# A change to a kernel

A Trainium2 kernel in Tile for eight cores. Each change is traced through the code before it is run; then its result is given, and at the end why.

## The inputs

From the reference program:

~~~python
D_MODEL = 1024
BATCH = 1
SEQ = 1024
DEPTH = 1
CHUNK = 64
D_MIX = D_MODEL
D_HGRN = D_MIX // 2
D_CONV = D_MIX - D_HGRN
HGRN_HEAD_DIM = 128
HGRN_HEADS = D_HGRN // HGRN_HEAD_DIM
CONV_WIDTH = 3
CONV_GROUPS = 8
EPS = 1e-6
IN_COLS = 4 * D_HGRN + 4 * D_CONV
kernel_name = "hgrn2_shortconv_parallel_hybrid"
_drawn_inputs = setup_float32
def setup_float32(seed: int = 0) -> dict:
    key = jax.random.key(0)
    ks = jax.random.split(key, 9)
    f32 = jnp.float32
    x = jax.random.normal(ks[0], (BATCH, SEQ, D_MODEL), f32)
    norm_gain = 1.0 + 0.02 * jax.random.normal(ks[1], (DEPTH, D_MODEL), f32)
    w_in = jax.random.normal(ks[2], (DEPTH, D_MODEL, IN_COLS), f32) * D_MODEL ** -0.5
    lb_logits = 1.0 + 0.1 * jax.random.normal(ks[3], (DEPTH + 1, D_HGRN), f32)
    conv_w = jax.random.normal(ks[4], (DEPTH, CONV_WIDTH, D_CONV), f32) * CONV_WIDTH ** -0.5
    hgrn_norm_gain = 1.0 + 0.02 * jax.random.normal(ks[5], (DEPTH, D_HGRN), f32)
    conv_norm_gain = 1.0 + 0.02 * jax.random.normal(ks[6], (DEPTH, D_CONV), f32)
    w_out = jax.random.normal(ks[7], (DEPTH, D_MIX, D_MODEL), f32) * D_MIX ** -0.5
    final_norm_gain = 1.0 + 0.02 * jax.random.normal(ks[8], (D_MODEL,), f32)
    return {"x": x, "norm_gain": norm_gain, "w_in": w_in, "lb_logits": lb_logits,
            "conv_w": conv_w, "hgrn_norm_gain": hgrn_norm_gain,
            "conv_norm_gain": conv_norm_gain, "w_out": w_out,
            "final_norm_gain": final_norm_gain}
def setup_float32(seed=0):
    import zlib
    import numpy as np
    out = dict(_drawn_inputs(seed))
    spreads = {}
    factors = {}
    for name, (base, spread) in spreads.items():
        noise = np.random.default_rng([zlib.crc32(name.encode()), seed]).standard_normal(out[name].shape)
        drawn = base * np.exp(spread * noise) if base else spread * noise
        out[name] = __import__('jax').numpy.asarray(drawn.astype(out[name].dtype))
    for name, factor in factors.items():
        out[name] = (out[name] * factor).astype(out[name].dtype)
    return out
def setup_inputs():
    return {k: jnp.asarray(v).astype(jnp.bfloat16) for k, v in setup_float32(0).items()}
~~~

## The kernel

This version passes the check below.

~~~python
import ml_dtypes
import numpy as np
import concourse.bass as bass
import concourse.tile as tile
from concourse import mybir
from concourse.kernels.custom_comms.operand import DstId, remote_transfer
from concourse.libnrt import (
    TRN2_NUM_CORES_PER_NODE,
    PhysicalAddress,
    get_dma_mask_from_physical,
    logical_to_physical_core_id,
)
NODE = TRN2_NUM_CORES_PER_NODE
FP = mybir.dt.float32
BF = mybir.dt.bfloat16
ACT = mybir.ActivationFunctionType
ALU = mybir.AluOpType
P = 128
T = 512
EPS = 1e-6
def input_shard_spec():
    heads = ("core_b", "hbm")
    return {
        "x": (None, "core_a", None),
        "lb_logits": (None, heads),
        "conv_w": (None, None, heads),
        "hgrn_norm_gain": (None, heads),
        "conv_norm_gain": (None, heads),
    }
def _peer(node, lg, rank):
    src = logical_to_physical_core_id(lg, node, trn_type="TRN2")
    dst = logical_to_physical_core_id(lg - lg % 8 + rank, node, trn_type="TRN2")
    pa = PhysicalAddress.from_phys(dst)
    return DstId(rid=pa.rid, pnc=pa.pnc), get_dma_mask_from_physical(src, dst)
def _pick(mask, taken, n):
    free = [e for e in range(16) if (mask & ~taken) >> e & 1][:n]
    assert len(free) == n
    return sum(1 << e for e in free)
def kernel(tc: tile.TileContext, ins: dict, outs: list) -> None:
    nc = tc.nc
    x = ins["x"][0]
    w_in = ins["w_in"][0]
    w_out = ins["w_out"][0]
    out = outs[0][0]
    eye = np.eye(P, dtype=np.float32)
    s = np.arange(P)
    tri = (s[:, None] % 64 <= s[None, :64]).astype(np.float32)
    blk = (s[:, None] // 64 == s[None, :] // 64).astype(np.float32) / 64.0
    ctab = nc.inline_tensor(np.concatenate([eye, tri, blk], axis=1).astype(ml_dtypes.bfloat16), name="ctab")
    with (
        tc.sbuf_pool(name="sb", bufs=1) as sb,
        tc.psum_pool(name="ps", bufs=8) as ps,
    ):
        def bank(shape, dt=FP, name="bank"):
            return ps.tile(shape, dt, name=name, tag="bank")
        E = mybir.EngineType
        ms = tc.manual_schedule(engines={E.Activation, E.PE, E.DVE, E.Pool})
        ms.__enter__()
        nc.scalar.preload_act_table_set("silu_and_others")
        xt = []
        h_t = nc.tensor.partition_id() % 4
        for m in range(4):
            xm = sb.tile([P, 1024], BF, name=f"x{m}")
            nc.sync.dma_start(out=xm[:], in_=x[m * P : (m + 1) * P, :])
            xt.append(xm)
        rows = sb.tile([16, P], BF, name="rows")
        cst = sb.tile([P, 320], BF, name="cst")
        warm = sb.tile([P, T], BF, name="warm")
        nc.vector.memset(rows[:], 0.0)
        nc.vector.memset(warm[:], 0.0)
        nc.scalar.dma_start(out=cst[:], in_=ctab[:, :])
        nc.scalar.dma_start(out=rows[0:8, :], in_=ins["norm_gain"][0].rearrange("(r c) -> r c", c=P))
        nc.scalar.dma_start(out=rows[10:12, :], in_=ins["lb_logits"][:, :])
        nc.gpsimd.dma_start(out=rows[8:9, :], in_=ins["hgrn_norm_gain"][:, :])
        nc.gpsimd.dma_start(out=rows[9:10, :], in_=ins["conv_norm_gain"][:, :])
        nc.gpsimd.dma_start(out=rows[12:15, :], in_=ins["conv_w"][0])
        ident = cst[:, 0:128]
        tri2 = cst[:, 128:192]
        blkones = cst[:, 192:320]
        pid = nc.sync.partition_id()
        h_s = pid % 4
        col = dict(q=0, f=1, i=2, za=3, u=4, b=5, c=6, zb=7)
        w_v = w_in.rearrange("(k p) c -> p k c", p=P)
        W = {g: sb.tile([P, 8, P], BF, name=f"w_{g}") for g in col}
        def load_w(g):
            nc.sync.dma_start(out=W[g][:], in_=w_v[:, :, bass.ds(h_s * P + col[g] * 512, P)])
        for g in ("f", "i", "q", "u", "c"):
            load_w(g)
        wo = sb.tile([P, 8, 1024], BF, name="wo")
        def load_wo(which):
            for n in which:
                row = ((h_g + n % 4) % 4) * P + n // 4 * 512
                nc.gpsimd.dma_start(out=wo[:, n, :], in_=w_out[bass.ds(row, P), :])
        s_in = sb.tile([P, P + 2], BF, name="s_in")
        mix_in = [sb.tile([P, 3, P], BF, name=f"mix_in{i}") for i in range(2)]
        rb = sb.tile([P, 8, 1024], BF, name="rb")
        coll = tc.collective(
            replica_groups=[list(range(8))],
            shared_outs=[s_in[:], mix_in[0][:], mix_in[1][:], rb[:]],
            sems=13,
        )
        cc = coll.__enter__()
        sem_s = cc.sems[0]
        sem_m = cc.sems[1:3]
        sem_o = [None] + list(cc.sems[3:10])
        sem_h = [None] + list(cc.sems[10:13])
        def arms():
            for arm in tc.SwitchCoreId([mybir.EngineType.Pool], n=4 * NODE):
                yield arm.node_id_4 & 1, arm.logical, arm.logical % 8
        zero = sb.tile([P, P + 2], BF, name="zero")
        nc.gpsimd.memset(zero[:], 0.0)
        ones = sb.tile([P, P], BF, name="ones")
        nc.vector.memset(ones[:], 1.0 / P)
        unit = sb.tile([P, P], BF, name="unit")
        nc.vector.memset(unit[:], 1.0)
        nhalf = sb.tile([P, 1], FP, name="nhalf")
        nc.gpsimd.memset(nhalf[:], -0.5)
        epst = sb.tile([P, 1], FP, name="epst")
        nc.vector.memset(epst[:], EPS)
        reset = sb.tile([P, 2, P], BF, name="reset")
        nc.vector.memset(reset[:], 1.0)
        nc.vector.memset(reset[:, :, 0:1], 0.0)
        sc = sb.tile([P, 4, P], BF, name="sc")
        nc.vector.memset(sc[:], 0.0)
        par = sb.tile([P, 16], FP, name="par")
        lbd = sb.tile([P, 4], FP, name="lbd")
        nfb = sb.tile([P, 1], FP, name="nfb")
        gain_a, gain_b = par[:, 8:9], par[:, 9:10]
        fa, fb = lbd[:, 2:3], lbd[:, 3:4]
        cw = par[:, 12:15]
        hT = sb.tile([P, 8, T], BF, name="hT")
        ss = sb.tile([P, 8], FP, name="ss")
        rs = sb.tile([P, 4], FP, name="rs")
        diag = [sb.tile([P, P], BF, name=f"diag{m}") for m in range(4)]
        junk = [sb.tile([P, 1024], BF, name=f"junk{m}") for m in range(4)]
        wb = bank([P, T])
        def spin(n):
            for _ in range(n):
                nc.tensor.matmul(wb[:], warm[:, 0:P], warm[:], start=True, stop=True)
        spin(3)
        def stat_act(m, cut=640):
            nc.scalar.activation(junk[m][:, 0:cut], xt[m][:, 0:cut], ACT.Square, scale=1.0 / 32, accum_out=ss[:, m : m + 1])
        def stat_dve(m, cut=640):
            nc.vector.scalar_tensor_tensor(
                junk[m][:, cut:], xt[m][:, cut:], 1.0 / 1024, xt[m][:, cut:], ALU.mult, ALU.mult, accum_out=ss[:, m + 4 : m + 5])
        def stat_end(m):
            c = ss[:, m : m + 1]
            nc.vector.tensor_scalar(c, c, ss[:, m + 4 : m + 5], EPS, ALU.add, ALU.add)
            nc.gpsimd.tensor_tensor(rs[:, m : m + 1], c, nhalf[:], ALU.pow)
        def mkdiag(m):
            nc.vector.tensor_scalar(diag[m][:], ident, rs[:, m : m + 1], None, ALU.mult)
        pp = bank([P, 16], BF)
        def trans(tp, m):
            for k in range(8):
                nc.tensor.matmul(
                    tp[k // 2][:, k % 2, (m % 2) * P : (m % 2 + 1) * P], xt[m][:, k * P : (k + 1) * P], ident, start=True, stop=True)
        def evac_dve(pair, tp, j):
            sl = slice(pair * 256, (pair + 1) * 256)
            nc.vector.tensor_tensor(
                hT[:, 2 * j : 2 * j + 2, sl], tp[j][:], par[:, 2 * j : 2 * j + 2].unsqueeze(2).to_broadcast([P, 2, 256]), ALU.mult)
        def evac_act(pair, tp, j):
            sl = slice(pair * 256, (pair + 1) * 256)
            for i in range(2):
                k = 2 * j + i
                nc.scalar.activation(hT[:, k, sl], tp[j][:, i, :], ACT.Copy, scale=par[:, k : k + 1])
        th = sb.tile([P, T], FP, name="th")
        lf = sb.tile([P, T], FP, name="lf")
        kk = sb.tile([P, T], FP, name="kk")
        b = sb.tile([P, 4, P], FP, name="b")
        be = sb.tile([P, 4, P], FP, name="be")
        enb = sb.tile([P, T], FP, name="enb")
        eb = sb.tile([P, 4, P], FP, name="eb")
        kinv = sb.tile([P, T], BF, name="kinv")
        flat = lambda ap: ap.rearrange("p a c -> p (a c)")
        rsb = sb.tile([P, T], BF, name="rsb")
        tp0 = [bank([P, 2, 256]) for _ in range(4)]
        tp1 = [bank([P, 2, 256]) for _ in range(4)]
        for m in range(2):
            stat_act(m)
            stat_dve(m)
            stat_end(m)
            trans(tp0, m)
        nc.tensor.transpose(pp[:], rows[:], cst[0:16, 0:16])
        stat_act(2)
        stat_dve(2)
        nc.vector.tensor_copy(par[:], pp[:])
        evac_dve(0, tp0, 0)
        evac_act(0, tp0, 2)
        stat_end(2)
        evac_dve(0, tp0, 1)
        evac_act(0, tp0, 3)
        trans(tp1, 2)
        trans(tp1, 3)
        evac_dve(1, tp1, 0)
        evac_act(1, tp1, 2)
        stat_dve(3, 448)
        stat_act(3, 448)
        mkdiag(0)
        mkdiag(1)
        stat_end(3)
        evac_act(1, tp1, 3)
        evac_dve(1, tp1, 1)
        h_g = nc.gpsimd.partition_id() % 4
        mkdiag(2)
        rs_ps = [bank([P, 256]) for _ in range(2)]
        f_ps = [bank([P, 256]) for _ in range(2)]
        korder = [0, 1, 4, 5, 6, 7, 2, 3]
        def proj_f(hf, ks=korder):
            for k in ks:
                nc.tensor.matmul(f_ps[hf][:], W["f"][:, k, :], hT[:, k, hf * 256 : (hf + 1) * 256], start=(k == 0), stop=(k == 3))
        def rs_rows(hf):
            for m in (2 * hf, 2 * hf + 1):
                nc.tensor.matmul(rs_ps[hf][:, (m % 2) * P : (m % 2 + 1) * P], unit[:], diag[m][:], start=True, stop=True)
        def tanh_f(hf):
            sl = slice(hf * 256, (hf + 1) * 256)
            nc.vector.tensor_tensor(th[:, sl], f_ps[hf][:], rsb[:, sl], ALU.mult)
            nc.scalar.activation(th[:, sl], th[:, sl], ACT.Tanh, scale=0.5)
        def save_rs(hf):
            nc.scalar.copy(rsb[:, hf * 256 : (hf + 1) * 256], rs_ps[hf][:])
        v_ps = bank([P, 4, P])
        def proj_v(ms_, ks=range(8)):
            for m in ms_:
                for k in ks:
                    nc.tensor.matmul(v_ps[:, m, :], hT[:, k, m * P : (m + 1) * P], W["i"][:, k, :], start=(k == 0), stop=(k == 7))
        proj_f(0)
        proj_f(1, korder[:4])
        rs_rows(0)
        proj_f(1, korder[4:])
        save_rs(0)
        mkdiag(3)
        rs_rows(1)
        save_rs(1)
        proj_v(range(4))
        tanh_f(0)
        tanh_f(1)
        nc.vector.tensor_sub(lbd[:, 0:1], par[:, 10:11], par[:, 11:12])
        nc.scalar.activation(lbd[:, 1:2], lbd[:, 0:1], ACT.Tanh, scale=0.5)
        nc.vector.tensor_scalar(lbd[:, 2:3], lbd[:, 1:2], 0.25, 0.75, ALU.mult, ALU.add)
        nc.vector.tensor_scalar(lbd[:, 3:4], lbd[:, 1:2], -0.25, 0.25, ALU.mult, ALU.add)
        nc.vector.tensor_scalar(nfb[:], fb, -1.0, None, ALU.mult)
        for g in ("b", "za", "zb"):
            load_w(g)
        xr = sb.tile([P, 1024], BF, name="xr")
        nc.sync.dma_start(out=xr[:], in_=x[bass.ds(h_s * P, P), :])
        fg = sb.tile([P, 1024], BF, name="fg")
        nc.sync.dma_start(out=fg[:], in_=ins["final_norm_gain"][None, :].to_broadcast([P, 1024]))
        hn = sb.tile([P, 8, T], BF, name="hn")
        for k in range(4):
            nc.gpsimd.tensor_tensor(hn[:, k, :], hT[:, k, :], rsb[:], ALU.mult)
        load_wo([0, 4])
        def proj_k(acc, g, ks, rhs):
            for k in ks:
                nc.tensor.matmul(acc, W[g][:, k, :], rhs(k), start=(k == 0), stop=(k == 7))
        def raw(k):
            return hT[:, k, :]
        def full(k):
            return hn[:, k, :]
        nc.scalar.preload_act_table_set("natural_log_exp_and_others")
        halves = [(slice(h * 256, (h + 1) * 256), slice(2 * h, 2 * h + 2)) for h in range(2)]
        for sl, s2 in halves:
            nc.scalar.activation(lf[:, sl], th[:, sl], ACT.Ln, bias=fa, scale=fb)
            nc.vector.tensor_scalar(kk[:, sl], th[:, sl], nfb[:], fb, ALU.mult, ALU.add)
        def norm_dve(k):
            nc.vector.tensor_tensor(hn[:, k, :], hT[:, k, :], rsb[:], ALU.mult)
        norm_dve(4)
        v = sb.tile([P, 4, P], BF, name="v")
        def save_v(ms_):
            for m in ms_:
                nc.scalar.activation(v[:, m, :], v_ps[:, m, :], ACT.Copy, scale=rs[:, m : m + 1])
        save_v(range(2))
        q_ps = bank([P, T])
        proj_k(q_ps[:], "q", range(8), raw)
        for sl, s2 in halves:
            nc.vector.tensor_tensor_scan(flat(b[:, s2, :]), flat(reset[:]), lf[:, sl], 0.0, ALU.mult, ALU.add)
            nc.vector.tensor_tensor(be[:, s2, :], b[:, s2, :], b[:, s2, 63:64].to_broadcast([P, 2, P]), ALU.subtract)
        norm_dve(5)
        for sl, s2 in halves:
            nc.scalar.activation(enb[:, sl], flat(be[:, s2, :]), ACT.Exp, scale=-1.0)
            nc.vector.tensor_mul(kinv[:, sl], kk[:, sl], enb[:, sl])
            if s2.start == 0:
                save_v([2])
        nc.scalar.activation(flat(eb[:]), flat(be[:]), ACT.Exp)
        norm_dve(6)
        norm_dve(7)
        e63 = sb.tile([P, 4], FP, name="e63")
        nc.scalar.activation(e63[:], b[:, :, 63], ACT.Exp)
        save_v([3])
        u_p = bank([P, T])
        proj_k(u_p[:], "u", range(8), raw)
        kT_ps = bank([P, 4, P], BF)
        for m in range(4):
            nc.tensor.transpose(kT_ps[:, m, :], kinv[:, m * P : (m + 1) * P], ident)
        c_p = bank([P, T])
        def proj_c(ks):
            for k in ks:
                nc.tensor.matmul(c_p[:], W["c"][:, k, :], hn[:, k, :], start=(k == 4), stop=(k == 3))
        proj_c([4, 5, 0])
        kT = sb.tile([P, 4, P], BF, name="kT")
        nc.scalar.copy(kT[:], kT_ps[:])
        us = sb.tile([P, T], BF, name="us")
        ur = sb.tile([P, T], FP, name="ur")
        nc.scalar.copy(ur[:], u_p[:])
        nc.gpsimd.tensor_tensor(us[:], ur[:], rsb[:], ALU.mult)
        ebr = sb.tile([P, T], FP, name="ebr")
        nc.vector.tensor_mul(ebr[:], flat(eb[:]), rsb[:])
        qd = sb.tile([P, 4, P], BF, name="qd")
        nc.vector.tensor_mul(flat(qd[:]), q_ps[:], ebr[:])
        G = sb.tile([P, 4], FP, name="G")
        nc.vector.tensor_mul(G[:, 0:3], eb[:, 0:3, 127], e63[:, 1:4])
        up = bank([P, 4, P])
        for m in range(4):
            nc.tensor.matmul(up[:, m, :], kT[:, m, :], v[:, m, :], start=True, stop=True)
        proj_c([1, 6, 7, 2, 3])
        X = [None]
        t0 = sb.tile([P, P], FP, name="t0")
        nc.vector.tensor_copy(t0[:], up[:, 0, :])
        tcur = t0[:]
        pf = sb.tile([P, 4], FP, name="pf")
        nc.gpsimd.tensor_copy(pf[:, 0:1], e63[:, 0:1])
        for m in range(3):
            xm = sb.tile([P, P], BF, name=f"X{m + 1}")
            tn = sb.tile([P, P], FP, name=f"t{m + 1}")
            nc.vector.scalar_tensor_tensor(tn[:], tcur, G[:, m : m + 1], up[:, m + 1, :], ALU.mult, ALU.add)
            nc.scalar.activation(xm[:], tcur, ACT.Copy, scale=G[:, m : m + 1])
            X.append(xm)
            tcur = tn[:]
            nc.gpsimd.tensor_tensor(pf[:, m + 1 : m + 2], pf[:, m : m + 1], G[:, m : m + 1], ALU.mult)
        s_end = sb.tile([P, P + 2], BF, name="s_end")
        nc.vector.tensor_mul(s_end[:, P:], c_p[:, T - 2 :], us[:, T - 2 :])
        nc.vector.tensor_scalar(s_end[:, 0:P], tcur, eb[:, 3, 127:128], None, ALU.mult)
        for node, lg, r in arms():
            dst, mask = _peer(node, lg, r ^ 4)
            cc.remote_dma_fused([remote_transfer(
                dst_ids=[dst], dma_engine_mask=_pick(mask, 0, 8), remote_sem=sem_s.sem,
                src=s_end[:] if r < 4 else zero[:], dst=s_in[:])])
        cc.wait_inc(sem_s, 8, acquire=[s_in[:]])
        sd_ps = bank([P, 4, 64])
        sf_ps = bank([64, 4, 64])
        for m in range(4):
            lo, hi = kinv[:, m * P : m * P + 64], kinv[:, m * P + 64 : (m + 1) * P]
            nc.tensor.matmul(sd_ps[0:64, m, :], lo, qd[:, m, 0:64], start=True, stop=True)
            nc.tensor.matmul(sd_ps[64:128, m, :], hi, qd[:, m, 64:], start=True, stop=True)
            nc.tensor.matmul(sf_ps[:, m, :], lo, qd[:, m, 64:], start=True, stop=True)
        nc.scalar.copy(sc[0:64, :, 64:], sf_ps[:])
        cu = sb.tile([P, T + 2], BF, name="cu")
        qf = sb.tile([P, 4, P], BF, name="qf")
        nc.gpsimd.tensor_tensor(qf[:], qd[:], pf[:].unsqueeze(2).to_broadcast([P, 4, P]), ALU.mult)
        load_wo([1, 2, 3, 5, 6, 7])
        nc.vector.tensor_mul(cu[:, 2:], c_p[:], us[:])
        y1 = sb.tile([P, T], FP, name="y1")
        nc.scalar.activation(y1[:], cu[:, 2:], ACT.Copy, scale=cw[:, 2:3])
        for lo in (0, 64):
            part = slice(lo, lo + 64)
            nc.vector.tensor_tensor(
                sc[part, :, part], sd_ps[part], tri2[part].unsqueeze(1).to_broadcast([64, 4, 64]), ALU.mult)
        y2 = sb.tile([P, T], FP, name="y2")
        y3 = sb.tile([P, T], FP, name="y3")
        def tap(i, c0, c1):
            src, dst = ((y2, y3), (y1, y2))[i]
            nc.vector.scalar_tensor_tensor(
                dst[:, c0:c1], cu[:, i + c0 : i + c1], cw[:, i : i + 1], src[:, c0:c1], ALU.mult, ALU.add)
        tap(1, 2, T)
        nc.scalar.copy(cu[:, 0:2], s_in[:, P:])
        tap(1, 0, 2)
        tap(0, 0, T)
        t_b = bank([P, 12])
        t_p = [t_b[:, 0:4].rearrange("p (a c) -> p a c", c=1), t_b[:, 4:12].rearrange("p (a c) -> p a c", c=2)]
        b_p = bank([P, T])
        proj_k(b_p[:], "b", range(6), full)
        o_ps = bank([P, T])
        for m in range(4):
            nc.tensor.matmul(o_ps[:, m * P : (m + 1) * P], v[:, m, :], sc[:, m, :], start=(m == 0), stop=False, skip_group_check=True)
        for m in range(1, 4):
            nc.tensor.matmul(o_ps[:, m * P : (m + 1) * P], X[m][:], qd[:, m, :], start=False, stop=False, skip_group_check=True)
        nc.tensor.matmul(o_ps[:], s_in[:, 0:P], flat(qf[:]), start=False, stop=True, skip_group_check=True)
        proj_k(b_p[:], "b", range(6, 8), full)
        sq_a = sb.tile([P, T], BF, name="sq_a")
        nc.scalar.activation(sq_a[:], o_ps[:], ACT.Square)
        yb = sb.tile([P, T], BF, name="yb")
        nc.vector.tensor_mul(yb[:], b_p[:], y3[:])
        sq_b = sb.tile([P, T], BF, name="sq_b")
        nc.vector.tensor_mul(sq_b[:], yb[:], yb[:])
        r_p = [bank([P, 4, P]) for _ in range(2)]
        za_p = bank([P, T])
        zb_p = [bank([P, 256]) for _ in range(2)]
        lt = [sb.tile([P, 4, g], FP, name=f"lt{g}") for g in (1, 2)]
        rt = sb.tile([P, 4, 2], BF, name="rt")
        rw = [sb.tile([P, 4, g, P // g], BF, name=f"rw{g}") for g in (1, 2)]
        og = sb.tile([P, T], FP, name="og")
        def means(ab):
            sq, col_ = ((sq_a, ones[:, 0:1]), (sq_b, blkones[:, 0:P:64]))[ab]
            for m in range(4):
                nc.tensor.matmul(t_p[ab][:, m, :], sq[:, m * P : (m + 1) * P], col_, start=True, stop=True)
            nc.scalar.activation(lt[ab][:], t_p[ab], ACT.Ln, bias=epst[:])
        def spread(ab):
            for m in range(4):
                nc.tensor.matmul(
                    r_p[ab][:, m, :], flat(rw[ab][:, m]), ident, start=(m == 0), stop=(m == 3), skip_group_check=True)
        def proj_zb(hf, ks):
            for k in ks:
                nc.tensor.matmul(
                    zb_p[hf][:], W["zb"][:, k, :], hn[:, k, hf * 256 : (hf + 1) * 256], start=(k == 0), stop=(k == 7))
        means(0)
        nc.scalar.activation(rw[0][:, :, 0, :], lt[0][:].to_broadcast([P, 4, P]), ACT.Exp, scale=-0.5)
        proj_k(za_p[:], "za", range(4), full)
        spread(0)
        nc.scalar.activation(og[:], o_ps[:], ACT.Copy, scale=gain_a)
        means(1)
        nc.scalar.activation(rt[:], lt[1][:], ACT.Exp, scale=-0.5)
        nc.scalar.preload_act_table_set("silu_and_others")
        cols = [slice(n * 256, (n + 1) * 256) for n in range(4)]
        acc = [o_ps[:, cols[0]], b_p[:, cols[0]], r_p[0][:, 0:2, :].rearrange("p a c -> p (a c)")]
        def residual(n):
            nc.vector.tensor_copy(acc[n], xr[:, cols[n]])
        residual(1)
        residual(0)
        nc.vector.tensor_copy(rw[1][:], rt[:].unsqueeze(3).to_broadcast([P, 4, 2, 64]))
        proj_k(za_p[:], "za", range(4, 8), full)
        proj_zb(0, range(2))
        spread(1)
        proj_zb(0, range(2, 8))
        proj_zb(1, range(8))
        on = [sb.tile([P, T], BF, name=f"on{ab}") for ab in range(2)]
        sz_b = sb.tile([P, T], BF, name="sz_b")
        mix = [sb.tile([P, T], BF, name=f"mix{h}") for h in range(2)]
        def send_mix(ab):
            for node, lg, r in arms():
                tr, taken = [], 0
                for slot in range(3):
                    j = (r - slot - 1) % 4
                    dst, mask = _peer(node, lg, (r & 4) + j)
                    m = _pick(mask, taken, 4)
                    taken |= m
                    tr.append(remote_transfer(
                        dst_ids=[dst], dma_engine_mask=m, remote_sem=sem_m[ab].sem,
                        src=mix[ab][:, j * P : (j + 1) * P], dst=mix_in[ab][:, slot, :]))
                cc.remote_dma_fused(tr)
        nc.vector.tensor_mul(on[0][:], og[:], flat(r_p[0][:]))
        residual(2)
        sz_a = sb.tile([P, T], BF, name="sz_a")
        for hf in range(2):
            sl = slice(hf * 256, (hf + 1) * 256)
            nc.scalar.activation(sz_a[:, sl], za_p[:, sl], ACT.Silu)
            nc.vector.tensor_mul(mix[0][:, sl], on[0][:, sl], sz_a[:, sl])
        nc.vector.scalar_tensor_tensor(on[1][:], yb[:], gain_b, flat(r_p[1][:]), ALU.mult, ALU.mult)
        send_mix(0)
        for hf in range(2):
            sl = slice(hf * 256, (hf + 1) * 256)
            nc.scalar.activation(sz_b[:, sl], zb_p[hf][:], ACT.Silu)
            nc.vector.tensor_mul(mix[1][:, sl], on[1][:, sl], sz_b[:, sl])
        send_mix(1)
        nc.scalar.preload_act_table_set("natural_log_exp_and_others")
        pid_a = nc.scalar.partition_id()
        for ab in range(2):
            cc.wait_inc(sem_m[ab], 12, acquire=[mix_in[ab][:]])
        y = sb.tile([P, 1024], BF, name="y")
        yss = sb.tile([P, 9], FP, name="yss")
        yj = sb.tile([P, 1024], BF, name="yj")
        yo = sb.tile([P, 1024], BF, name="yo")
        acc.append(bank([P, 256])[:])
        nc.tensor.matmul(acc[3], ident, xr[:, cols[3]], start=True, stop=False, skip_group_check=True)
        for ab in range(2):
            for a, c in zip(acc, cols):
                nc.tensor.matmul(a, mix[ab][:, bass.ds(h_t * P, P)], wo[:, 4 * ab, c], start=False, stop=False, skip_group_check=True)
        for a, c in zip(acc, cols):
            for h in range(3):
                nc.tensor.matmul(a, mix_in[0][:, h, :], wo[:, 1 + h, c], start=False, stop=False, skip_group_check=True)
        for n, (a, c) in enumerate(zip(acc, cols)):
            for h in range(3):
                nc.tensor.matmul(a, mix_in[1][:, h, :], wo[:, 5 + h, c], start=False, stop=(h == 2), skip_group_check=True)
            nc.scalar.activation(yj[:, c], a, ACT.Square, accum_out=yss[:, n : n + 1])
        def gain(n):
            nc.vector.tensor_tensor(y[:, cols[n]], acc[n], fg[:, cols[n]], ALU.mult)
        gain(0)
        nc.vector.tensor_scalar(yss[:, 4:5], yss[:, 0:1], 1.0 / 1024, EPS, ALU.mult, ALU.add)
        gain(1)
        for n in (1, 2):
            nc.vector.scalar_tensor_tensor(yss[:, 4 + n : 5 + n], yss[:, n : n + 1], 1.0 / 1024, yss[:, 3 + n : 4 + n], ALU.mult, ALU.add)
        gain(2)
        gain(3)
        nc.scalar.activation(yss[:, 7:8], yss[:, 3:4], ACT.Ln, scale=1.0 / 1024, bias=yss[:, 6:7])
        nc.scalar.activation(yss[:, 8:9], yss[:, 7:8], ACT.Exp, scale=-0.5)
        lr = [slice(0, 512), slice(512, 1024)]
        for c in lr:
            nc.vector.tensor_scalar(yo[:, c], y[:, c], yss[:, 8:9], None, ALU.mult)
        ms.__exit__(None, None, None)
        via = {6: 3, 7: 5}
        back = {3: 6, 5: 7}
        for node, lg, r in arms():
            if r == 0:
                for k in (1, 2, 3):
                    for c, sem in zip(lr, (sem_h[k], sem_o[k])):
                        cc.wait_inc(sem, 16, acquire=[rb[:, k, c]])
                for k in range(4, 8):
                    cc.wait_inc(sem_o[k], 16 if k == 6 else 8, acquire=[rb[:, k, :]])
            else:
                def send(to, n, src, slot, sem):
                    dst, mask = _peer(node, lg, to)
                    cc.remote_dma_fused([remote_transfer(
                        dst_ids=[dst], dma_engine_mask=_pick(mask, 0, n), remote_sem=sem.sem, src=src, dst=slot)])
                if r < 4:
                    for c, sem in zip(lr, (sem_h[r], sem_o[r])):
                        send(0, 16, yo[:, c], rb[:, r, c], sem)
                else:
                    send(via.get(r, 0), 16 if r == 7 else 8, yo[:], rb[:, r, :], sem_o[r])
                if r in back:
                    k = back[r]
                    cc.wait_inc(sem_o[k], 8 if r == 3 else 16, acquire=[rb[:, k, :]])
                    send(0, 16 if r == 3 else 8, rb[:, k, :], rb[:, k, :], sem_o[k])
        coll.__exit__(None, None, None)
        def store(eng, idx, k, c, src):
            eng.dma_start(out=out[k * P : (k + 1) * P, c], in_=src, cond=(idx == 0))
        full_row = slice(0, 1024)
        sp, act = (nc.sync, pid), (nc.scalar, pid_a)
        store(*sp, 0, lr[0], yo[:, lr[0]])
        store(*act, 0, lr[1], yo[:, lr[1]])
        for q, k, n in ((sp, 1, 0), (act, 1, 1), (sp, 2, 0), (act, 3, 0), (sp, 4, 2), (act, 2, 1), (sp, 3, 1), (act, 5, 2), (sp, 6, 2), (act, 7, 2)):
            c = (lr + [full_row])[n]
            store(*q, k, c, rb[:, k, c])
~~~

## The check

Each version is built for the chip and then run in the instruction-level simulator with its race detector on. The run must end, and the outputs must be finite and agree with the reference within bounds. A version can fail by a data race, a semaphore race, a deadlock, NaN or inf, wrong values, a read of memory that it has not written, or a refusal by the build. The simulator fills memory that was never written with NaN and refuses most reads of bytes that still belong to an earlier tile. Tile gives a tile its slot at its first write; tiles of one tag take their slots in the order in which the code first writes them, while other ready work may be reordered; a deadlock over slots is found when the kernel is built.

## Change 1, to the kernel above

~~~diff
--- before.py
+++ after.py
@@ -89,8 +89,8 @@
         wo = sb.tile([P, 8, 1024], BF, name="wo")
         def load_wo(which):
             for n in which:
-                row = ((h_g + n % 4) % 4) * P + n // 4 * 512
-                nc.gpsimd.dma_start(out=wo[:, n, :], in_=w_out[bass.ds(row, P), :])
+                row = ((h_s + n % 4) % 4) * P + n // 4 * 512
+                nc.sync.dma_start(out=wo[:, n, :], in_=w_out[bass.ds(row, P), :])
         s_in = sb.tile([P, P + 2], BF, name="s_in")
         mix_in = [sb.tile([P, 3, P], BF, name=f"mix_in{i}") for i in range(2)]
         rb = sb.tile([P, 8, 1024], BF, name="rb")
@@ -200,7 +200,6 @@
         stat_end(3)
         evac_act(1, tp1, 3)
         evac_dve(1, tp1, 1)
-        h_g = nc.gpsimd.partition_id() % 4
         mkdiag(2)
         rs_ps = [bank([P, 256]) for _ in range(2)]
         f_ps = [bank([P, 256]) for _ in range(2)]
@@ -245,7 +244,9 @@
         fg = sb.tile([P, 1024], BF, name="fg")
         nc.sync.dma_start(out=fg[:], in_=ins["final_norm_gain"][None, :].to_broadcast([P, 1024]))
         hn = sb.tile([P, 8, T], BF, name="hn")
-        for k in range(4):
+        rs2 = sb.tile([P, T], BF, name="rs2")
+        nc.gpsimd.tensor_tensor(rs2[:], rsb[:], rsb[:], ALU.mult)
+        for k in range(5):
             nc.gpsimd.tensor_tensor(hn[:, k, :], hT[:, k, :], rsb[:], ALU.mult)
         load_wo([0, 4])
         def proj_k(acc, g, ks, rhs):
@@ -262,7 +263,7 @@
             nc.vector.tensor_scalar(kk[:, sl], th[:, sl], nfb[:], fb, ALU.mult, ALU.add)
         def norm_dve(k):
             nc.vector.tensor_tensor(hn[:, k, :], hT[:, k, :], rsb[:], ALU.mult)
-        norm_dve(4)
+        norm_dve(5)
         v = sb.tile([P, 4, P], BF, name="v")
         def save_v(ms_):
             for m in ms_:
@@ -273,34 +274,32 @@
         for sl, s2 in halves:
             nc.vector.tensor_tensor_scan(flat(b[:, s2, :]), flat(reset[:]), lf[:, sl], 0.0, ALU.mult, ALU.add)
             nc.vector.tensor_tensor(be[:, s2, :], b[:, s2, :], b[:, s2, 63:64].to_broadcast([P, 2, P]), ALU.subtract)
-        norm_dve(5)
         for sl, s2 in halves:
             nc.scalar.activation(enb[:, sl], flat(be[:, s2, :]), ACT.Exp, scale=-1.0)
             nc.vector.tensor_mul(kinv[:, sl], kk[:, sl], enb[:, sl])
             if s2.start == 0:
                 save_v([2])
         nc.scalar.activation(flat(eb[:]), flat(be[:]), ACT.Exp)
-        norm_dve(6)
-        norm_dve(7)
         e63 = sb.tile([P, 4], FP, name="e63")
         nc.scalar.activation(e63[:], b[:, :, 63], ACT.Exp)
         save_v([3])
         u_p = bank([P, T])
         proj_k(u_p[:], "u", range(8), raw)
+        c_p = bank([P, T])
+        def proj_c(ks):
+            for k in ks:
+                nc.tensor.matmul(c_p[:], W["c"][:, k, :], hT[:, k, :], start=(k == 0), stop=(k == 7))
+        proj_c(range(1))
         kT_ps = bank([P, 4, P], BF)
         for m in range(4):
             nc.tensor.transpose(kT_ps[:, m, :], kinv[:, m * P : (m + 1) * P], ident)
-        c_p = bank([P, T])
-        def proj_c(ks):
-            for k in ks:
-                nc.tensor.matmul(c_p[:], W["c"][:, k, :], hn[:, k, :], start=(k == 4), stop=(k == 3))
-        proj_c([4, 5, 0])
+        proj_c(range(1, 4))
         kT = sb.tile([P, 4, P], BF, name="kT")
         nc.scalar.copy(kT[:], kT_ps[:])
         us = sb.tile([P, T], BF, name="us")
         ur = sb.tile([P, T], FP, name="ur")
         nc.scalar.copy(ur[:], u_p[:])
-        nc.gpsimd.tensor_tensor(us[:], ur[:], rsb[:], ALU.mult)
+        nc.gpsimd.tensor_tensor(us[:], ur[:], rs2[:], ALU.mult)
         ebr = sb.tile([P, T], FP, name="ebr")
         nc.vector.tensor_mul(ebr[:], flat(eb[:]), rsb[:])
         qd = sb.tile([P, 4, P], BF, name="qd")
@@ -310,7 +309,7 @@
         up = bank([P, 4, P])
         for m in range(4):
             nc.tensor.matmul(up[:, m, :], kT[:, m, :], v[:, m, :], start=True, stop=True)
-        proj_c([1, 6, 7, 2, 3])
+        proj_c(range(4, 8))
         X = [None]
         t0 = sb.tile([P, P], FP, name="t0")
         nc.vector.tensor_copy(t0[:], up[:, 0, :])
@@ -345,35 +344,38 @@
         cu = sb.tile([P, T + 2], BF, name="cu")
         qf = sb.tile([P, 4, P], BF, name="qf")
         nc.gpsimd.tensor_tensor(qf[:], qd[:], pf[:].unsqueeze(2).to_broadcast([P, 4, P]), ALU.mult)
+        nc.gpsimd.memset(wo[:, 1, 0:1], 0.0)
         load_wo([1, 2, 3, 5, 6, 7])
-        nc.vector.tensor_mul(cu[:, 2:], c_p[:], us[:])
-        y1 = sb.tile([P, T], FP, name="y1")
-        nc.scalar.activation(y1[:], cu[:, 2:], ACT.Copy, scale=cw[:, 2:3])
         for lo in (0, 64):
             part = slice(lo, lo + 64)
             nc.vector.tensor_tensor(
                 sc[part, :, part], sd_ps[part], tri2[part].unsqueeze(1).to_broadcast([64, 4, 64]), ALU.mult)
+        nc.vector.tensor_mul(cu[:, 2:], c_p[:], us[:])
+        y1 = sb.tile([P, T], FP, name="y1")
+        nc.scalar.activation(y1[:], cu[:, 2:], ACT.Copy, scale=cw[:, 2:3])
         y2 = sb.tile([P, T], FP, name="y2")
         y3 = sb.tile([P, T], FP, name="y3")
         def tap(i, c0, c1):
             src, dst = ((y2, y3), (y1, y2))[i]
             nc.vector.scalar_tensor_tensor(
                 dst[:, c0:c1], cu[:, i + c0 : i + c1], cw[:, i : i + 1], src[:, c0:c1], ALU.mult, ALU.add)
+        norm_dve(6)
         tap(1, 2, T)
         nc.scalar.copy(cu[:, 0:2], s_in[:, P:])
         tap(1, 0, 2)
+        norm_dve(7)
         tap(0, 0, T)
         t_b = bank([P, 12])
         t_p = [t_b[:, 0:4].rearrange("p (a c) -> p a c", c=1), t_b[:, 4:12].rearrange("p (a c) -> p a c", c=2)]
         b_p = bank([P, T])
-        proj_k(b_p[:], "b", range(6), full)
+        proj_k(b_p[:], "b", range(4), full)
         o_ps = bank([P, T])
         for m in range(4):
             nc.tensor.matmul(o_ps[:, m * P : (m + 1) * P], v[:, m, :], sc[:, m, :], start=(m == 0), stop=False, skip_group_check=True)
         for m in range(1, 4):
             nc.tensor.matmul(o_ps[:, m * P : (m + 1) * P], X[m][:], qd[:, m, :], start=False, stop=False, skip_group_check=True)
         nc.tensor.matmul(o_ps[:], s_in[:, 0:P], flat(qf[:]), start=False, stop=True, skip_group_check=True)
-        proj_k(b_p[:], "b", range(6, 8), full)
+        proj_k(b_p[:], "b", range(4, 8), full)
         sq_a = sb.tile([P, T], BF, name="sq_a")
         nc.scalar.activation(sq_a[:], o_ps[:], ACT.Square)
         yb = sb.tile([P, T], BF, name="yb")
@@ -391,7 +393,6 @@
             sq, col_ = ((sq_a, ones[:, 0:1]), (sq_b, blkones[:, 0:P:64]))[ab]
             for m in range(4):
                 nc.tensor.matmul(t_p[ab][:, m, :], sq[:, m * P : (m + 1) * P], col_, start=True, stop=True)
-            nc.scalar.activation(lt[ab][:], t_p[ab], ACT.Ln, bias=epst[:])
         def spread(ab):
             for m in range(4):
                 nc.tensor.matmul(
@@ -400,22 +401,23 @@
             for k in ks:
                 nc.tensor.matmul(
                     zb_p[hf][:], W["zb"][:, k, :], hn[:, k, hf * 256 : (hf + 1) * 256], start=(k == 0), stop=(k == 7))
-        means(0)
-        nc.scalar.activation(rw[0][:, :, 0, :], lt[0][:].to_broadcast([P, 4, P]), ACT.Exp, scale=-0.5)
-        proj_k(za_p[:], "za", range(4), full)
-        spread(0)
-        nc.scalar.activation(og[:], o_ps[:], ACT.Copy, scale=gain_a)
-        means(1)
-        nc.scalar.activation(rt[:], lt[1][:], ACT.Exp, scale=-0.5)
-        nc.scalar.preload_act_table_set("silu_and_others")
         cols = [slice(n * 256, (n + 1) * 256) for n in range(4)]
         acc = [o_ps[:, cols[0]], b_p[:, cols[0]], r_p[0][:, 0:2, :].rearrange("p a c -> p (a c)")]
-        def residual(n):
-            nc.vector.tensor_copy(acc[n], xr[:, cols[n]])
-        residual(1)
-        residual(0)
-        nc.vector.tensor_copy(rw[1][:], rt[:].unsqueeze(3).to_broadcast([P, 4, 2, 64]))
-        proj_k(za_p[:], "za", range(4, 8), full)
+        def residual(copy, n):
+            copy(acc[n], xr[:, cols[n]])
+        means(0)
+        nc.scalar.activation(lt[0][:], t_p[0], ACT.Ln, bias=epst[:])
+        nc.scalar.activation(rw[0][:, :, 0, :], lt[0][:].to_broadcast([P, 4, P]), ACT.Exp, scale=-0.5)
+        nc.scalar.preload_act_table_set("silu_and_others")
+        nc.scalar.activation(og[:], o_ps[:], ACT.Copy, scale=gain_a)
+        residual(nc.scalar.copy, 0)
+        residual(nc.scalar.copy, 1)
+        proj_k(za_p[:], "za", range(3), full)
+        spread(0)
+        means(1)
+        nc.vector.tensor_scalar(lt[1][:], t_p[1], EPS, None, ALU.add)
+        nc.gpsimd.tensor_tensor(rt[:], lt[1][:], nhalf[:].unsqueeze(2).to_broadcast([P, 4, 2]), ALU.pow)
+        proj_k(za_p[:], "za", range(3, 8), full)
         proj_zb(0, range(2))
         spread(1)
         proj_zb(0, range(2, 8))
@@ -436,7 +438,8 @@
                         src=mix[ab][:, j * P : (j + 1) * P], dst=mix_in[ab][:, slot, :]))
                 cc.remote_dma_fused(tr)
         nc.vector.tensor_mul(on[0][:], og[:], flat(r_p[0][:]))
-        residual(2)
+        nc.vector.tensor_copy(rw[1][:], rt[:].unsqueeze(3).to_broadcast([P, 4, 2, 64]))
+        residual(nc.vector.tensor_copy, 2)
         sz_a = sb.tile([P, T], BF, name="sz_a")
         for hf in range(2):
             sl = slice(hf * 256, (hf + 1) * 256)
~~~

### Trace

1. Hunks in order.
- `load_wo`: the index goes from `h_g` to `h_s`, and the queue from gpsimd to sync; touches `wo`.
- `h_g` is removed.
- New tile `rs2` (bf16, [128, 512]) written by Pool; the Pool norm loop covers k = 0..4 instead of 0..3.
- `norm_dve(4)` becomes `norm_dve(5)`; the old calls for 5, 6 and 7 are removed, and 6 and 7 return among the conv taps.
- `c_p` is created before `kT_ps` and multiplies `hT` instead of `hn`, in order 0, 1..3, 4..7.
- `us` uses `rs2` in place of `rsb`.
- A memset of `wo[:, 1, 0:1]` precedes the second `load_wo`.
- The `sc` masks move ahead of the `cu` product.
- `b_p` is split 4 + 4 instead of 6 + 2.
- `means` loses its Ln; the call order around `spread(0)` and `means(1)` changes; `rt` comes from a DVE add and a Pool pow; residuals 0 and 1 go to ScalarE.
- The copy into `rw[1]` moves from before `proj_k(za_p[:], "za", range(4, 8), full)` to after the product into `on[0]`.

2. `wo` loads. Does sync know the row? `h_s = pid % 4` with `pid = nc.sync.partition_id()` comes before any call of `load_wo`. For h_s = 3: n = 0 gives row 384, n = 1 gives (4 % 4)·128 = 0, n = 7 gives ((3 + 3) % 4)·128 + 512 = 768. All rows end within 1024. `h_g` has no other reader: the final matmuls use `h_t`. The memset writes column 0 of slice 1, and the n = 1 DMA overwrites the slice later in the trace, so Tile orders the pair as write after write. The memset is bf16 in SBUF on Pool, which is legal. Closed.

3. `c_p` scaling. Before, c_p was W_c times normalized `hn` and us was u·rs. Now c_p lacks one factor rs and `us = ur * rs2` carries rs². Both consumers of c_p, `s_end[:, P:]` and `cu[:, 2:]`, multiply by `us`, so the product is unchanged apart from bf16 rounding of rs². `rs2` is written from `rsb` after both `save_rs` calls in the code and before `us`. Both inputs of the Pool product are in SBUF. Closed.

4. `c_p` accumulation. The start flag is `k == 0`, the first matmul issued is `proj_c(range(1))`, i.e. k = 0, and the last is k = 7 with stop. Tile `kT_ps` lies in a different bank, so its transposes in between cannot clear c_p's bits; the Trainium skill's PSUM page limits the clearing by a first matmul to the one bank it writes. Closed.

5. Bank order. The first writes now run v_ps, q_ps, u_p, c_p, kT_ps, up, sd_ps, sf_ps. Does any need more than eight? At kT_ps the tiles with code still ahead are q_ps, u_p, c_p and kT_ps. At sf_ps they are c_p, sd_ps and sf_ps. The later set is b_p, o_ps, t_b, za_p, r_p[0], zb_p[0], r_p[1], zb_p[1], exactly eight. The order of their first writes is unchanged: `means(0)`, then za, then `spread(0)`, then zb, then `spread(1)`. The ninth, `acc[3]`, comes after t_b's last read. Closed as far as slots go.

6. `hn` writers. Pool writes k = 0..4, DVE writes 5, then 6 and 7 among the taps. The first reader is `proj_k(b_p[:], "b", range(4), full)`, later in code than all eight. `proj_c` no longer reads hn. The split at 4 keeps start on k = 0 and stop on k = 7. Each index is written once under the name read. Closed.

7. Mask move. `sc` diagonal blocks are still written before the `o_ps` matmuls that read `sc[:, m, :]`, and the `cu` product still precedes the taps. Closed.

8. Residuals on ScalarE. `residual(nc.scalar.copy, 0)` writes fp32 into `o_ps[:, 0:256]` from bf16 `xr`. ScalarE may write 4-byte dtypes to PSUM. The readers that must precede it are the Square into `sq_a` and the copy into `og`, both earlier on the same engine and tracked by Tile. For b_p the reader is DVE's product into `yb`, earlier in code. Would the later matmuls without start add onto the residual? The bits of those columns were set by the earlier matmuls, and the Trainium skill's PSUM page says ScalarE writes leave the bits alone, so they accumulate. Closed.

9. `rt`. `nc.vector.tensor_scalar(lt[1][:], t_p[1], EPS, None, ALU.add)` has one PSUM input and an fp32 SBUF output of [128, 4, 2]. Pool then computes pow with `nhalf[:].unsqueeze(2).to_broadcast([P, 4, 2])`; both inputs are in SBUF, so Pool does not touch PSUM. The value is (mean + EPS)^-0.5, as Ln and Exp gave. `lt[0]` keeps its Ln, now after `means(0)`, and the Silu table preload follows its Exp. The later `og` is a Copy with a scale, and the residuals are plain copies. Closed.

10. `rw[1]`. Who writes it before its read? The reader is inside `spread(1)`: `nc.tensor.matmul(r_p[ab][:, m, :], flat(rw[ab][:, m]), ident, ...)` with ab = 1, so m = 0 reads `rw[1][:, 0]`, a [128, 128] stationary operand; m = 3 reads the last quarter. The lines around the call, retained as context, are:
`proj_zb(0, range(2))`, `spread(1)`, `proj_zb(0, range(2, 8))`.
The sole writer of `rw[1]` is `nc.vector.tensor_copy(rw[1][:], rt[:].unsqueeze(3)...)`. The old copy line is deleted from before `proj_k(za_p[:], "za", range(4, 8), full)`. The new one stands after `nc.vector.tensor_mul(on[0][:], og[:], flat(r_p[0][:]))`, which follows `spread(1)`, `proj_zb(1, range(8))` and the definition of `send_mix`.

11. Could the call be deferred? `spread` is an ordinary function that emits its four matmuls when called. Tile derives dependences from access history, so at the read there is no earlier write to wait on; the later DVE write becomes a write after read behind the matmuls. PE is also under the manual schedule, which keeps the traced order. Could some other name write the bytes? `rw[0]` is a separate tile written by the Exp; `rw[1]` has no memset, DMA or activation. So all four matmuls read a tile with no write ahead of them; it has not even received a slot, since the slot comes with the first write.

12. Consequence and remaining places. No cycle arises: the DVE copy waits on PE, and PE waits for nothing from it. `r_p[1]` would feed `on[1]`, then `mix[1]` and the output, but the unwritten read comes first. The `residual(nc.vector.tensor_copy, 2)` still follows the product that reads `r_p[0]`, and is sound.

13. Weighing. The arithmetic, banks, queues and residuals hold. The one fault is certain on every schedule: `spread(1)` reads `rw[1]` before its only write. The forecast is a read of memory never written. A NaN further on would be its result, and a refusal by the builder over the tile without a slot would be the same fault met earlier.

Verdict before the run: it reads memory that it has not written, or goes out of bounds (chance of passing: 3 in 100).

### Result

The version read memory that it had not written, or went out of bounds.

~~~text
concourse.bass_interp.WorkerFailure: Worker process crashed during simulation: 1 (exit code 1), 3 (exit code 1), 4 (exit code 1), 5 (exit code 1), 7 (exit code 1), 8 (exit code 1)
Worker 1 raised RuntimeError: Attempt to read data for sbuf tensor rw2_1028 (id: 89) accessed memory that's uninitialized
(The other workers' errors are in this exception's `raised`, and on stderr.)
~~~

## Trying a fix

Steps 10 and 11 found this fault: the message's `rw2_1028` is `rw[1]`, named `rw2` by g = 2, here on worker 1. The repair must write it after `rt` and before `spread(1)`; directly behind the pow does both.

~~~diff
--- before.py
+++ after.py
@@ -418,4 +418,5 @@
         nc.vector.tensor_scalar(lt[1][:], t_p[1], EPS, None, ALU.add)
         nc.gpsimd.tensor_tensor(rt[:], lt[1][:], nhalf[:].unsqueeze(2).to_broadcast([P, 4, 2]), ALU.pow)
+        nc.vector.tensor_copy(rw[1][:], rt[:].unsqueeze(3).to_broadcast([P, 4, 2, 64]))
         proj_k(za_p[:], "za", range(3, 8), full)
         proj_zb(0, range(2))
@@ -439,5 +440,4 @@
                 cc.remote_dma_fused(tr)
         nc.vector.tensor_mul(on[0][:], og[:], flat(r_p[0][:]))
-        nc.vector.tensor_copy(rw[1][:], rt[:].unsqueeze(3).to_broadcast([P, 4, 2, 64]))
         residual(nc.vector.tensor_copy, 2)
         sz_a = sb.tile([P, T], BF, name="sz_a")
~~~

All four matmuls of `spread(1)` now follow the full write of `rw[1]`. The new chain runs means(1), DVE add, Pool pow, DVE copy, `spread(1)`; none of its early links waits on a later one, so no cycle arises. Tile and bank counts stay unchanged. What the crash hid is the remaining risk: the residuals on ScalarE, the bf16 `rs2`, and the `wo` loads on sync. Their dependences hold in the code, so passing is likely. Chance of passing: 88 in 100.

The patched version passed the check.

The pass confirms that `rw[1]` is now written before its read, with no slot deadlock, race or wrong value in the simulator; the patched version was not run on a chip. The patch cures the fault. On DVE the copy, which waits for Pool's pow, again precedes the product into `on[0]`, so that part of the change's order is given up. Directly above `spread(1)` would serve as well.

## Why change 1 failed

The rule comes from how Tile derives dependences: `spread` issues its matmuls when called, and a read waits only for writes already traced. Before the change the copy stood above the call, and that alone protected these matmuls.

A chip would be harmed too: nothing in the code fills `rw[1]` before the matmuls, so they would multiply stale SBUF bytes into `r_p[1]`, and through `on[1]` and `mix[1]` into the output. That is read from the code, not run on a chip.

The trace in hindsight. The forecast was right, by the real cause; steps 10 and 11 decided it.

The pass of the patched version settles, in the simulator and for the patched version as a whole, the doubts on the rescaled `c_p`, the Pool pow, the ScalarE residuals and the bank order.

To carry over. When a change moves a write of a tile, find every read of the tile, counting a read inside a helper at the place where the helper is called, and check that each read that needs the write still comes after it in the code.
